# A change to a kernel

A Trainium2 kernel in raw Bass. Each change is traced through the code before it is run; then its result is given, and at the end why.

## The inputs

From the reference program:

~~~python
D_MODEL = 1024
BATCH = 1
SEQ = 512
DEPTH = 1
DEC_BATCH = 8
DEC_SEQ = 1
PAST_LEN = 4096
PAGE_SIZE = 128
A_WIDTH = D_MODEL
A_GROUPS = 8
A_GROUP_DIM = A_WIDTH // A_GROUPS
A_CHUNK = 128
B_DK = 128
B_DV = 128
B_HEADS = D_MODEL // B_DV
B_QK = B_HEADS * B_DK
B_V = B_HEADS * B_DV
C_QKV = 2 * B_QK + B_V
B_CONV = 4
B_CHUNK = 64
N_MEM = 256
M_HEADS = 4
M_HEAD_DIM = D_MODEL // M_HEADS
M_Q = M_HEADS * M_HEAD_DIM
N_GROUPS = 4
EXP_PER_GROUP = 8
N_EXPERTS = N_GROUPS * EXP_PER_GROUP
TOP_K = 2
D_EXPERT = 512
EPS = 1e-6
PROJ_SIZES = (A_WIDTH, A_WIDTH, C_QKV, B_V, B_HEADS, B_HEADS, M_Q, 3 * D_MODEL)
PROJ_WIDTH = 2 * A_WIDTH + C_QKV + B_V + 2 * B_HEADS + M_Q + 3 * D_MODEL
kernel_name = 'hybrid_gmlp_gdn_memxattn_hiermoe_step'
F32 = jnp.float32
~~~

The reference program's inputs, by name, type and shape:

~~~text
x_prompt: float32 [1, 512, 1024]
x_sample: float32 [8, 1, 1024]
mem_prompt: float32 [1, 256, 1024]
cache_mem_k: float32 [1, 8, 256, 4, 256]
cache_mem_v: float32 [1, 8, 256, 4, 256]
state_gdn: float32 [1, 8, 8, 128, 128]
state_conv: float32 [1, 8, 3, 3072]
norm_mix: float32 [1, 1024]
w_in: float32 [1, 1024, 10256]
b_gate: float32 [1, 3072]
w_s: float32 [1, 8, 128, 128]
b_s: float32 [1, 8, 128]
norm_a_v: float32 [1, 1024]
w_conv: float32 [1, 4, 3072]
a_log: float32 [1, 8]
dt_bias: float32 [1, 8]
norm_gdn_out: float32 [1, 128]
norm_mem: float32 [1, 1024]
w_mem_kv: float32 [1, 1024, 2048]
w_o: float32 [1, 1024, 1024]
norm_ffn: float32 [1, 1024]
w_router_group: float32 [1, 1024, 4]
b_router_group: float32 [1, 4]
w_router_expert: float32 [1, 1024, 32]
b_router_expert: float32 [1, 32]
w_exp_gate: float32 [1, 4, 8, 1024, 512]
w_exp_up: float32 [1, 4, 8, 1024, 512]
w_exp_down: float32 [1, 4, 8, 512, 1024]
norm_final: float32 [1024]
~~~

## The kernel

This version passes the check below. Parts that the changes do not touch are left out, as marked.

~~~python
from contextlib import ExitStack
import numpy as np
import concourse.bass as bass
from concourse import mybir
F32 = mybir.dt.float32
F32R = mybir.dt.float32r
BF16 = mybir.dt.bfloat16
I32 = mybir.dt.int32
ALU = mybir.AluOpType
ACT = mybir.ActivationFunctionType
AX = mybir.AxisListType
D = 1024
SEQ = 512
NS = 8
T = SEQ + NS
HALF = T // 2
KD = D // 128
NM = 256
NH = 8
MH = 4
CH = 128
NCH = SEQ // CH
BLK = 256
NG, EPG = 4, 8
NE = NG * EPG
DE = 512
CAP = 64
TT, NT = 104, 5
EPS = 1e-6
NPAIR = NE // 2
SC = 2 * KD
BLOCKS = [("av", 4), ("au", 4), ("mk", 4), ("mv", 4), ("ga", 4), ("qm", 4), ("gb", 4), ("z", 4),
          ("gc", 4), ("qkv", 12), ("wo", 4)]
BLOCK_KIND = [name for name, n in BLOCKS for _ in range(n)]
FIRST_BLOCK = {name: BLOCK_KIND.index(name) for name, _ in BLOCKS}
NBLK = len(BLOCK_KIND)
WO_BLOCK = FIRST_BLOCK["wo"]
WO_TILE = 2 * WO_BLOCK
QKV_TILE = 2 * FIRST_BLOCK["qkv"]
CONST = {}
# ... lines 41 to 47 stand in the diff
NCONST = _at
PARAM = {}
# ... lines 50 to 56 left out
def make_constants():
    c = np.zeros((128, NCONST), np.float32)
    p, f = np.arange(128)[:, None], np.arange(128)[None, :]
    def put(name, value):
        a, b = CONST[name]
        c[:, a:b] = value
# ... lines 63 to 69 left out
    put("merge", np.concatenate([below(s) for s in (2, 4, 8, 16, 32, 64)], axis=1))
    put("slots", np.arange(CAP))
    put("rounds", CAP * np.arange(1, 9))
# ... lines 73 to 78 stand in the diff
    return c
def make_schedule():
    after = {}
    def put(j, *events):
        after.setdefault(j, []).extend(events)
# ... lines 84 to 136 left out
def build_step(nc, a, o):
    ctx = ExitStack()
    with ctx:
        def sem(name):
            return ctx.enter_context(nc.semaphore(name))
# ... lines 142 to 151 left out
        def place(name, shape, region, off=0, dt=F32):
            return nc.alloc_sbuf_tensor_at(name, shape, dt, offset=base + 4 * (words[region] + off))
        def fixed(name, shape, dt=F32):
# ... lines 155 to 160 left out
        consts = fixed("consts", [128, NCONST])
        params = fixed("params", [128, NPARAM])
        rstd = fixed("rstd", [128, T])
# ... lines 164 to 180 left out
        n_rounds = fixed("n_rounds", [1, 8], I32)
        def const(name, rows=128):
            x, y = CONST[name]
            return consts[0:rows, x:y]
        def param(name, i=None, n=1):
            x, y = PARAM[name]
            return params[:, x:y] if i is None else params[:, x + i:x + i + n]
# ... lines 188 to 208 left out
        x1 = place("x1", [128, KD, T], "M")
# ... lines 210 to 212 left out
        h2 = place("h2", [128, KD, T], "ZG")
        ht_h = place("ht_h", [128, KD, T], "HT", 0, F32R)
# ... lines 215 to 225 stand in the diff
        xpad = [place(f"xpad{i}", [128, 528], "CQ", i * 528) for i in range(2)]
        cacc = [place(f"cacc{i}", [128, T], "CQ", 1056 + i * T) for i in range(2)]
        cvs = place("cvs", [128, 24, 4, NS], "CQ", 2112)
        cvs_sum = place("cvs_sum", [128, 24, NS], "CQ", 2880)
        s_rows = place("s_rows", [128, 2, 1024], "CQ", 0)
        s_kq = place("s_kq", [128, NS, 32], "MKV", 3336)
        s_sv = place("s_sv", [128, 2, NH, NS], "CQ", 2048)
# ... lines 233 to 238 stand in the diff
        ext = place("ext", [128, 24, 4, NS], "MKV", 1024)
        convp = place("convp", [128, 24, 3], "MKV", 1792)
# ... lines 241 to 250 left out
        k_tok = place("k_tok", [NS, NH, 128], "RAW")
        u_tok = place("u_tok", [NS, NH, 128], "RAW", 1024)
        u_diag = [place(f"u_diag{i}", [NS, NS, 128], "RAW", 2048 + 1024 * i) for i in range(2)]
# ... lines 254 to 260 stand in the diff
        moe_at = [0]
        def moe_buf(name, shape, dt=F32):
            t = place(name, shape, "MKV", 864 + moe_at[0], dt)
            moe_at[0] += (int(np.prod(shape[1:])) // (2 if dt == BF16 else 1) + 7) // 8 * 8
            assert moe_at[0] <= 4096 - 864
            return t
# ... lines 267 to 271 left out
        oh2 = moe_buf("oh2", [TT, NT, EPG])
        w8 = moe_buf("w8", [TT, NT, EPG])
        prod32 = moe_buf("prod32", [TT, NT, NG, EPG])
        comb = moe_buf("comb", [TT, NT, NE])
# ... lines 276 to 282 stand in the diff
        zoff = [0]
        def moe_z(name, shape, dt=F32):
            t = place(name, shape, "ZG", zoff[0], dt)
# ... lines 286 to 302 stand in the diff
                for h in range(2)]
        const_in = sem("const_in")
# ... lines 305 to 308 left out
        tile_mm = sem("tile_mm")
        psum_free = [sem(f"psum_free{i}") for i in range(3)]
        tile_act = sem("tile_act")
        sq_ready, rstd_ready = sem("sq_ready"), sem("rstd_ready")
# ... lines 313 to 321 left out
        out_mem, out_av, out_conv, out_st, out_y = (sem(n) for n in
# ... lines 323 to 337 left out
        delta_act = [sem(f"delta_act{i}") for i in range(2)]
        st_zero = sem("st_zero")
# ... lines 340 to 360 stand in the diff
        act_chain = sem("act_chain")
        block = ctx.enter_context(nc.Block())
# ... lines 363 to 373 left out
        def _(sp):
# ... lines 375 to 379 left out
            def load_kv(n):
                if n >= 4:
                    sp.wait_ge(kv_used, n - 3)
                src = a["cache_k"][n] if n < NS else a["cache_v"][n - NS]
                sp.dma_start(kv_ring[:, n % 4, :], src).then_inc(kv_loaded[n % 4], 16)
            def pair(w, e, n):
                return a[w][bass.ds(e, n)].rearrange("o p (k n) -> p o k n", o=n, n=DE if w != "w_down" else D)
            def load_pair(e, used=None):
                if used is not None:
                    sp.wait_ge(gate_mm, used)
# ... lines 390 to 410 left out
            for ev in SCHEDULE:
# ... lines 412 to 443 left out
                elif ev[0] == "conv_s":
# ... lines 445 to 448 left out
                    sp.wait_ge(tile_mm, WO_TILE)
# ... lines 450 to 474 left out
            sp.wait_ge(rounds_set, 1)
            rounds = sp.value_load(n_rounds[0:1, 0:1], min_val=1, max_val=9)
            with sp.If(rounds > 1):
# ... lines 478 to 487 stand in the diff
            sp.wait_ge(out_conv, 32)
            sp.wait_ge(out_s0, 16)
        @block.tensor
        def _(pe):
            mm = nc.tensor.matmul
# ... lines 493 to 496 left out
            def sum_rows(out, src, ready, base_count, n, start=0):
                for k in range(KD):
                    pe.wait_ge(ready, base_count + k + 1)
                    for hf in range(2):
                        w = n // 2
                        last = mm(out[:, hf, 0:w], const("ones"), src[:, k, hf * w:(hf + 1) * w],
                                  start=(k == 0), stop=(k == KD - 1))
                return last
            def tile(j):
# ... lines 506 to 529 left out
                cs = slice(i * 128, (i + 1) * 128)
# ... lines 531 to 551 left out
            def delta(c):
# ... lines 553 to 573 left out
                        last = nc.tensor.transpose(out[:, u, :], src(4 * hh + u, u), const("ident"))
# ... lines 575 to 660 left out
                                lambda h, u: dl[hh][10][:, u, :])
                each("wk", wk)
# ... lines 663 to 732 stand in the diff
                    cs = slice(hf * 512, (hf + 1) * 512)
                    for f in range(DE // 128):
                        last = two(pp[2][:, hf, :], act_t[:, f, :], e_down[0][:, f, cs], e_down[1][:, f, cs],
                                   f == 0, f == DE // 128 - 1)
                    last.then_inc(y_mm, 1)
            pe.wait_ge(const_in, 32)
            for ev in SCHEDULE:
# ... lines 740 to 742 left out
                elif e == "x_sumsq":
                    begin(ev)
                    sum_rows(side, x_sq, sq_ready, 0, T).then_inc(side_mm, 1)
                elif e == "m_sumsq":
                    begin(ev)
                    sum_rows(side, mem_sq, sq_ready, 8, NM).then_inc(side_mm, 1)
                elif e == "a_sumsq":
                    begin(ev)
                    sum_rows(side, a_sq, a_sq_ready, 0, T).then_inc(side_mm, 1)
# ... lines 752 to 903 left out
                elif e in ("sd_ktok", "sd_utok"):
# ... lines 905 to 907 left out
                    for h in range(NH):
                        src = s_u[:, h, :] if e == "sd_utok" else qkv[:, NH + h, SEQ:T]
# ... lines 910 to 946 left out
                elif e == "f_sum":
# ... lines 948 to 953 left out
                    if k == KD - 1:
                        last.then_inc(fin_mm, 1)
                elif e == "router":
                    pe.wait_ge(wr_split, 1)
                    pe.wait_ge(h_lo, 32)
                    narrow(pp[0][0:NG + NE], w_r_h, w_r_l, hr_h, hr_l).then_inc(router_mm, 1)
                    pe.wait_ge(lg_t_ready, 1)
                    for t in range(NT):
                        last = nc.tensor.transpose(pp[0][0:TT, 0, t * (NG + NE):(t + 1) * (NG + NE)],
                                                   lg_t[:, t * TT:(t + 1) * TT],
                                                   const("ident", NG + NE)[:, 0:NG + NE])
                    last.then_inc(logits_mm, 1)
# ... lines 966 to 972 stand in the diff
                            last = nc.tensor.transpose(
                                pp[1 + t % 3][0:TT, k // 4, (k % 4) * 128:(k % 4 + 1) * 128],
                                h2[:, k, t * TT:(t + 1) * TT], const("ident"))
                        last.then_inc(ht_mm, 1)
                elif e == "rank":
# ... lines 978 to 983 left out
                    for s in range(NT):
                        last = mm(pp[0][:, 1, 160:160 + NE], ones_b[:], hit[:, s, :],
# ... lines 986 to 1003 stand in the diff
            chain = [0]
            def link(ins):
                chain[0] += 1
                ins.then_inc(act_chain, 1)
                act.wait_ge(act_chain, chain[0])
            def split_hi(b):
                act.wait_ge(raw_loaded[b % 2], 16 * (b // 2 + 1))
                if b >= 2:
                    act.wait_ge(tile_mm, 2 * (b - 1))
                fn(w_h[b % 2][:], raw[b % 2][:], ACT.Copy).then_inc(hi_ready, 1)
            def squares(dst, src, done):
                for k in range(KD):
                    fn(dst[:, k, :], src[:, k, :], ACT.Square).then_inc(done, 1)
            def root_mean(ps, n, w):
                dst = rstd[:, 0:w].rearrange("p (a n) -> p a n", a=2)
                link(fn(dst, ps[:, :, 0:w // 2], ACT.Ln, bias=const("eps"), scale=1.0 / n))
                return fn(rstd[:, 0:w], rstd[:, 0:w], ACT.Exp, scale=-0.5)
            def tile(j):
# ... lines 1022 to 1028 left out
                if what in ("av", "au"):
                    act.wait_ge(tile_mm, j + 1)
                    dst = av if what == "av" else au
                    fn(whole(dst[:, t, :]), ps, ACT.Gelu_apprx_tanh).then_inc(psum_free[j % 3], 1)
                elif what in ("ga", "gc"):
                    act.wait_ge(tile_mm, j + 1)
# ... lines 1035 to 1059 left out
            for ev in SCHEDULE:
# ... lines 1061 to 1161 left out
                elif e == "delta":
# ... lines 1163 to 1171 left out
                    for hh in range(2):
                        wp(hh, "turn_k")
                        for step, w_, dst in (("kb", dec_kb, 5), ("kd", dec_kd, 6)):
                            for u in range(4):
                                last = fn(dl[hh][dst][:, u, :], bank[hh][0][:, u, :], ACT.Copy,
                                          scale=w_[:, c, 4 * hh + u:4 * hh + u + 1])
                            last.then_inc(delta_act[hh], 1)
                        wp(hh, "turn_v")
                        for u in range(4):
                            last = fn(dl[hh][7][:, u, :], bank[hh][1][:, u, :], ACT.Copy,
                                      scale=beta[:, c, 4 * hh + u:4 * hh + u + 1])
# ... lines 1183 to 1192 left out
                elif e == "o_sum":
# ... lines 1194 to 1203 left out
                    link(fn(orn[:].rearrange("p (a n) -> p a n", a=2), pp[0][0:16, :, 0:HALF], ACT.Ln,
                            bias=const("eps", 16), scale=1.0 / 128))
                    fn(orn[:], orn[:], ACT.Exp, scale=-0.5).then_inc(on_rows, 1)
# ... lines 1207 to 1210 left out
                elif e == "m_split":
                    for k in range(KD):
                        act.wait_ge(on_done, k + 1)
                        fn(ht_h[:, k, :], mrg[:, k, :], ACT.Copy).then_inc(h_hi, 1)
                    act.wait_ge(wr_loaded, 16)
                    fn(w_r_h[:], w_r[:], ACT.Copy).then_inc(wr_hi, 1)
                elif e == "f_sum":
                    k = ev[1]
                    act.wait_ge(x1_ready, k + 1)
                    fn(h2[:, k, :], x1[:, k, :], ACT.Square).then_inc(sq_ready, 1)
                elif e == "f_sumsq":
                    nc.scalar.preload_act_table_set("natural_log_exp_and_others")
                    act.wait_ge(fin_mm, 1)
                    root_mean(pp[3], D, T).then_inc(rstd_ready, 1)
                    for k in range(KD):
                        act.wait_ge(h_norm, 16 + k + 1)
                        fn(hr_h[:, k, :], h2[:, k, :], ACT.Copy).then_inc(h_hi, 1)
                elif e == "router":
                    act.wait_ge(router_mm, 1)
                    fn(lg_t[:].rearrange("p (a n) -> p a n", a=2), pp[0][0:NG + NE, :, 0:HALF], ACT.Copy)\
                        .then_inc(lg_t_ready, 1)
                    act.wait_ge(lg_ready, 1)
# ... lines 1233 to 1254 stand in the diff
                            for j in range(2):
# ... lines 1256 to 1280 stand in the diff
            pool.wait_ge(const_in, 32)
            for ev in SCHEDULE:
                e = ev[0]
                if e == "tile":
# ... lines 1285 to 1290 left out
                    elif what == "gc":
                        out_of_psum(pool, j)
                        tt(mrg[:, t, :], mrg[:, t, :], qc[:, t, :], ALU.add).then_inc(gc_added, 1)
# ... lines 1294 to 1309 left out
                elif e == "x_sumsq":
                    pool.wait_ge(ws_loaded, 32)
                    tt(ws_t[:], ws_t[:], const("triu").rearrange("p (o n) -> p o n", o=1)
                       .to_broadcast([128, NH, CH]), ALU.mult).then_inc(ws_masked, 1)
                elif e == "ba":
                    pool.wait_ge(wba_hi, 1)
                    tt(w_ba_l[:], w_ba[:], w_ba_h[:].bitcast(F32), ALU.subtract).then_inc(wba_split, 1)
                elif e == "sd_outer":
# ... lines 1318 to 1320 left out
                    tt(s0[:, h, :, :], s0[:, h, :, :], s_bc[:, 1, :, h:h + 1].to_broadcast([128, NS, 128]),
                       ALU.mult).then_inc(sd_dec, 1)
# ... lines 1323 to 1328 stand in the diff
            ts_ = nc.vector.tensor_scalar
            stt = nc.vector.scalar_tensor_tensor
            copy = nc.vector.tensor_copy
            chain = [0]
            def link(ins):
                chain[0] += 1
                ins.then_inc(dve_chain, 1)
                dve.wait_ge(dve_chain, chain[0])
            def weights_lo(b):
                dve.wait_ge(hi_ready, b + 1)
                tt(w_l[b % 2][:], raw[b % 2][:], w_h[b % 2][:].bitcast(F32), ALU.subtract).then_inc(lo_ready, 1)
            def normed(dst, src, gain, n, done):
                for k in range(KD):
                    stt(dst[:, k, :], src[:, k, :], param(gain, k), rstd[:, 0:n], ALU.mult, ALU.mult)\
                        .then_inc(done, 1)
# ... lines 1344 to 1352 left out
            def split_lo(lo, hi, src, at):
                for k in range(KD):
                    dve.wait_ge(h_hi, at + k + 1)
                    tt(lo[:, k, :], src[:, k, :], hi[:, k, :].bitcast(F32), ALU.subtract).then_inc(h_lo, 1)
# ... lines 1357 to 1399 left out
            for ev in SCHEDULE:
# ... lines 1401 to 1665 left out
                elif e == "router":
# ... lines 1667 to 1693 left out
                    tt(r8[:, :, 4:8, 1], gl, wide(g_top, 4), ALU.subtract).then_inc(lg_ready, 1)
# ... lines 1695 to 1705 left out
                    o4 = one4.rearrange("p t (g o) -> p t g o", o=1).to_broadcast([TT, NT, NG, EPG])
                    def over_groups(x):
                        return x[:].rearrange("p t (o x) -> p t o x", o=1).to_broadcast([TT, NT, NG, EPG])
# ... lines 1709 to 1727 stand in the diff
                             hit[:], ALU.add, ALU.mult))
                    link(ts_(rank[:, :, 0:NE], rank[:, :, 0:NE], -1.0, None, ALU.add))
                    link(ts_(rank[:, :, NE:NE + 2], rank[:, :, 0:2], -float(CAP), None, ALU.add))
                    link(nc.vector.tensor_reduce(cnt[:, 0:1], pp[0][:, 1, 160:160 + NE], AX.X, ALU.max))
# ... lines 1732 to 1796 stand in the diff
    from concourse.bass_utils import run_bass_kernel_spmd as _run
# ... lines 1798 to 1806 left out
    part = {n: w_in[:, edge[i]:edge[i + 1]] for i, n in
# ... lines 1808 to 1820 left out
        axis=1)
    def rows(w, n):
        return w.reshape(NE, n, 128, -1).transpose(0, 2, 1, 3).reshape(NE, 128, -1)
# ... lines 1824 to 1858 left out
~~~

## The check

Each version is built for the chip and then run in the instruction-level simulator with its race detector on. The run must end, and the outputs must be finite and agree with the reference within bounds. A version can fail by a data race, a semaphore race, a deadlock, NaN or inf, wrong values, a read of memory that it has not written, or a refusal by the build. The simulator fills memory that was never written with NaN and refuses most reads of bytes that still belong to an earlier tile.

## Change 1, to the kernel above

~~~diff
--- before.py
+++ after.py
@@ -41,7 +41,7 @@
 _at = 0
 for _n, _w in [("ident", 128), ("ones", 128), ("triu", 128), ("strict", 128), ("first_t", 128),
                ("merge", 6 * 128), ("slots", CAP), ("rounds", 8), ("desc4", 4), ("desc8", 8),
-               ("eps", 1),
+               ("eps", 1), ("tok_hi", NT), ("tok_lo", NT),
                ("pick", 31), ("q_scale", 1), ("q_scale_all", 1)]:
     CONST[_n] = (_at, _at + _w)
     _at += _w
@@ -73,6 +73,9 @@
     put("desc4", np.arange(4, 0, -1))
     put("desc8", np.arange(8, 0, -1))
     put("eps", EPS)
+    tok = np.arange(128)[:, None] + TT * np.arange(NT)[None, :] + 1
+    put("tok_hi", tok // 256 * 256)
+    put("tok_lo", tok % 256)
     put("pick", np.arange(31) == 15)
     put("q_scale", np.where(p < NH, -0.5 * np.log(128.0), 0.0))
     put("q_scale_all", -0.5 * np.log(128.0))
@@ -215,11 +218,9 @@
         ht_l = place("ht_l", [128, KD, T], "HT", 8 * T, F32R)
         dl = [[place(f"dl{h}_{n}", [128, 4, 128], "HT", (11 * h + n) * 512) for n in range(11)]
               for h in range(2)]
-        h2p = [place(f"h2p{i}", [TT, NT, D], "HT", i * NT * D // 2, BF16) for i in range(3)]
-        h2r = [place(f"h2r{i}", [TT, D], "HT", 3 * NT * D // 2 + i * D) for i in range(2)]
-        lg_t = place("lg_t", [NG + NE, T], "HT", 3 * NT * D // 2 + 2 * D)
-        y_hi = place("y_hi", [128, D], "HT", 3 * NT * D // 2 + 2 * D, F32R)
-        y_lo = place("y_lo", [128, D], "HT", 3 * NT * D // 2 + 3 * D, F32R)
+        h2_tok = place("h2_tok", [TT, NT, D], "HT")
+        xg = [place(f"xg{i}", [128, D], "HT", NT * D + i * D) for i in range(2)]
+        lg_t = place("lg_t", [NG + NE, T], "HT", NT * D + 2 * D)
         mem = place("mem", [128, KD, NM], "CQ")
         mem_sq = place("mem_sq", [128, KD, NM], "CQ", 2048)
         qc = place("qc", [128, KD, T], "CQ")
@@ -233,6 +234,7 @@
         l2sq = [place(f"l2sq{i}", [128, SEQ], "CQ", 3072 + i * SEQ) for i in range(2)]
         osq = [place(f"osq{i}", [128, T], "HT", (8 + i) * T) for i in range(4)]
         x_res = place("x_res", [128, KD, T], "CQ")
+        y_sb = [place(f"y_sb{i}", [128, D], "CQ", i * D) for i in range(2)]
         mk = place("mk", [128, KD, NM], "MKV")
         mv = place("mv", [128, 2, D], "MKV", 2048)
         st = place("st", [128, NH, 128], "MKV")
@@ -254,7 +256,8 @@
         s0 = place("s0", [128, NH, NS, 128], "SPL")
         hr_h = place("hr_h", [128, KD, T], "RAW", 0, F32R)
         hr_l = place("hr_l", [128, KD, T], "RAW", KD * T, F32R)
-        fsq = place("fsq", [128, KD, T], "RA")
+        fsq = [place(f"fsq{i}", [128, KD, TT], "RAW", KD * TT * i) for i in range(2)]
+        yt = place("yt", [TT, NT, 2, D], "RA")
         e_gate = place("e_gate", [128, 2, KD, DE], "RA")
         e_up = place("e_up", [128, 2, KD, DE], "RAW")
         e_down = [place("e_down0", [128, DE // 128, D], "RA", 8192), place("e_down1", [128, DE // 128, D], "RAW", 8192)]
@@ -276,7 +279,7 @@
         strict_b = moe_buf("strict_b", [TT, TT], BF16)
         ones_b = moe_buf("ones_b", [TT, 128], BF16)
         hit = moe_buf("hit", [TT, NT, NE], BF16)
-        comb3 = moe_buf("comb3", [TT, NT, NE, 3], BF16)
+        vals = moe_buf("vals", [TT, NT, NE + 2, 6], BF16)
         comb_r = moe_buf("comb_r", [TT, NT, NE])
         rank = moe_buf("rank", [TT, NT, NE + 2])
         cnt = moe_buf("cnt", [128, NE + 16])
@@ -286,17 +289,19 @@
             zoff[0] += (int(np.prod(shape[1:])) // (2 if dt == BF16 else 1) + 7) // 8 * 8
             assert zoff[0] <= 8 * T, name
             return t
-        sel = [moe_z(f"sel{i}", [TT, NT, 2, CAP], BF16) for i in range(2)]
+        sel = moe_z("sel", [TT, NT, 2, CAP], BF16)
         xt = moe_z("xt", [128, KD, 128])
         sg = moe_z("sg", [128, DE])
         act_r = moe_z("act_r", [128, DE])
         act_t = moe_z("act_t", [128, DE // 128, 128])
-        slot_w = moe_z("slot_w", [128, 8])
-        pair_w = moe_z("pair_w", [TT, NT, 2, 3], BF16)
-        ident_b = moe_z("ident_b", [128, 128], BF16)
-        sel_t = [moe_z("sel_t0", [128, T], F32R),
-                 place("sel_t1", [128, T], "HT", 3 * NT * D // 2 + 4 * D, F32R)]
-        fill = moe_z("fill", [1, 8])
+        slot_w = [moe_z(f"slot_w{i}", [128, 1]) for i in range(2)]
+        slot_v = moe_z("slot_v", [128, 6])
+        slot_n = moe_z("slot_n", [128, 4])
+        rows_of = [moe_z(f"rows_of{i}", [128, 2], I32) for i in range(2)]
+        pair_v = moe_z("pair_v", [TT, NT, 2, 6], BF16)
+        fill = moe_z("fill", [128, 16])
+        h2_rows = nc.dram_tensor("h2_rows", (T, D), F32).ap()
+        y_rows = nc.dram_tensor("y_rows", (2 * T, D), F32).ap()
         pp = [ctx.enter_context(nc.psum_tensor(f"pp{i}", [128, 2, 512], F32)) for i in range(4)]
         side = pp[3]
         bank = [[pp[2 * h + i // 2][:, i % 2, :].rearrange("p (u n) -> p u n", u=4) for i in range(4)]
@@ -340,21 +345,22 @@
         xres_loaded, wr_loaded, wr_hi, wr_split = (sem(n) for n in
                                                    ("xres_loaded", "wr_loaded", "wr_hi", "wr_split"))
         x1_ready = sem("x1_ready")
-        router_mm, ht_mm, ht_hi, ht_lo = sem("router_mm"), sem("ht_mm"), sem("ht_hi"), sem("ht_lo")
+        router_mm, ht_mm, ht_out, h2_stored = sem("router_mm"), sem("ht_mm"), sem("ht_out"), sem("h2_stored")
         lg_ready, lg_exp, hit_ready, rank_mm, rounds_set = (sem(n) for n in (
             "lg_ready", "lg_exp", "hit_ready", "rank_mm", "rounds_set"))
         eg_loaded, eu_loaded = sem("eg_loaded"), sem("eu_loaded")
         ed_loaded = [sem(f"ed_loaded{i}") for i in range(2)]
-        sc_free = sem("sc_free")
-        sel_ready, pair_w_ready, gather_mm, xt_ready = (sem(n) for n in ("sel_ready", "pair_w_ready",
-                                                                         "gather_mm", "xt_ready"))
-        slot_w_ready, y_hi_ready = sem("slot_w_ready"), sem("y_hi_ready")
+        sel_ready, rows_mm, rows_ready = sem("sel_ready"), sem("rows_mm"), sem("rows_ready")
+        xg_loaded = [sem(f"xg_loaded{i}") for i in range(2)]
+        xt_mm, xt_ready = sem("xt_mm"), sem("xt_ready")
         gate_mm, gu_mm, silu_done, act_ready = (sem(n) for n in ("gate_mm", "up_mm", "silu_done", "act_ready"))
-        at_mm, at_out, y_mm, y_out = (sem(n) for n in ("act_turned_mm", "act_turned_out", "y_mm", "y_out"))
-        selt_mm, selt_out, sc_mm = (sem(n) for n in ("sel_turned_mm", "sel_turned_out", "sc_mm"))
+        at_mm, at_out, y_mm = sem("act_turned_mm"), sem("act_turned_out"), sem("y_mm")
+        y_act, y_dve = sem("y_left_half"), sem("y_right_half")
+        y_stored, y_free, xg_clear = sem("y_stored"), sem("y_free"), sem("xg_clear")
+        yt_loaded = [sem(f"yt_loaded{i}") for i in range(NT)]
+        y_sum, yt_mm, x2_ready = sem("y_sum"), sem("y_turned_mm"), sem("x2_ready")
         lg_t_ready, logits_mm = sem("lg_t_ready"), sem("logits_mm")
         sd_rows, sd_rows_out = sem("sd_rows"), sem("sd_rows_out")
-        ht_part, ht_mid = sem("ht_part"), sem("ht_mid")
         fin_mm, fin_sq, fin_done, rank_moved = (sem(n) for n in (
             "fin_mm", "fin_sq", "fin_done", "rank_moved"))
         dve_chain = sem("dve_chain")
@@ -478,10 +484,16 @@
                 with sp.Fori(1, rounds) as r:
                     with sp.Fori(0, NPAIR) as p:
                         load_pair(p * 2, r * NPAIR + p)
-            for k in range(KD):
-                sp.wait_ge(fin_done, k + 1)
-                sp.dma_start(o["y"][:, k * T:(k + 1) * T], x1[:, k, :]).then_inc(out_y, 16)
-            sp.wait_ge(out_y, 16 * KD)
+            sp.wait_ge(y_mm, rounds * (2 * NPAIR))
+            sp.wait_ge(y_free, rounds * NPAIR + 2)
+            for t in range(NT):
+                sp.dma_start(yt[:, t, :, :], y_rows.rearrange("(c t p) n -> t p c n", c=2, t=NT)[t])\
+                    .then_inc(yt_loaded[t], 16)
+            for t in range(NT):
+                sp.wait_ge(fin_done, t + 1)
+                sp.dma_start(o["y"].rearrange("p (k n) -> p k n", k=KD)[:, :, t * TT:(t + 1) * TT],
+                             x1[:, :, t * TT:(t + 1) * TT]).then_inc(out_y, 16)
+            sp.wait_ge(out_y, 16 * NT)
             sp.wait_ge(out_mem, 32)
             sp.wait_ge(out_av, 16)
             sp.wait_ge(out_st, 16)
@@ -663,70 +675,47 @@
                 each("uu", uu)
                 each("oo", oo)
                 each("ss", ss)
-            def gather(n, j):
+            def slot_rows(n):
                 pe.wait_ge(sel_ready, n + 1)
+                for t in range(NT):
+                    last = mm(pp[3][:, 0, 0:12], sel[:, t, :, :].rearrange("p a n -> p (a n)"),
+                              pair_v[:, t, :, :].rearrange("p a n -> p (a n)"), start=(t == 0), stop=(t == NT - 1))
+                last.then_inc(rows_mm, 1)
+            def turn_tokens(i, count):
+                pe.wait_ge(xg_loaded[i], count)
                 for k in range(KD):
-                    i = 0
-                    for t in range(NT):
-                        for src in h2p:
-                            last = mm(pp[0][:, k // 4, (k % 4) * 128:(k % 4 + 1) * 128],
-                                      src[:, t, k * 128:(k + 1) * 128], sel[j][:, t, :, :],
-                                      start=(i == 0), stop=(i == 3 * NT - 1))
-                            i += 1
-                last.then_inc(gather_mm, 1)
-            def scatter(n, j, s0_, s1_):
-                for s in range(s0_, s1_):
-                    dc, hf = s // 2, s % 2
-                    pe.wait_ge(sc_free, n * SC + s + 1)
-                    for part in (y_hi, y_lo):
-                        last = mm(pp[3][:, s % 2, 0:HALF], part[:, dc * 128:(dc + 1) * 128],
-                                  sel_t[1 - j][:, hf * HALF:(hf + 1) * HALF],
-                                  start=(part is y_hi), stop=(part is y_lo))
-                    last.then_inc(sc_mm, 1)
+                    last = nc.tensor.transpose(pp[0][:, k // 4, (k % 4) * 128:(k % 4 + 1) * 128],
+                                               xg[i][:, k * 128:(k + 1) * 128], const("ident"))
+                last.then_inc(xt_mm, 1)
             def two(out, lhs, w0, w1, start, stop):
                 for i, w in enumerate((w0, w1)):
                     rows = slice(i * CAP, (i + 1) * CAP)
                     last = mm(out[rows], lhs[:, rows], w, start=start, stop=stop, skip_group_check=True)
                 return last
-            def experts(n, j):
+            def experts(q, j):
+                n = q * 2 + j
                 pe.wait_ge(xt_ready, n + 1)
                 pe.wait_ge(eg_loaded, (n + 1) * 16)
                 for k in range(KD):
                     last = two(pp[1][:, 0, :], xt[:, k, :], e_gate[:, 0, k, :], e_gate[:, 1, k, :],
                                k == 0, k == KD - 1)
-                    if k == KD - 1:
-                        last.then_inc(gate_mm, 1)
-                    if k == 2:
-                        pe.wait_ge(y_out, n + 1)
-                    if k >= 3:
-                        scatter(n, j, k - 3, k - 2)
+                last.then_inc(gate_mm, 1)
+                pe.wait_ge(rows_ready, n + 1)
+                slot_rows(n + 1)
                 pe.wait_ge(eu_loaded, (n + 1) * 16)
                 for k in range(KD):
                     last = two(pp[1][:, 1, :], xt[:, k, :], e_up[:, 0, k, :], e_up[:, 1, k, :],
                                k == 0, k == KD - 1)
-                    if k == KD - 1:
-                        last.then_inc(gu_mm, 1)
-                    scatter(n, j, KD - 3 + k, KD - 2 + k)
-                pe.wait_ge(pair_w_ready, n + 1)
-                pe.wait_ge(silu_done, n + 1)
-                for t in range(NT):
-                    one = sel[j][:, t, :, :].rearrange("p a n -> p (a n)")
-                    mm(pp[1][:, 0, 0:6], one, pair_w[:, t, :, :].rearrange("p a n -> p (a n)"),
-                       start=(t == 0), stop=(t == NT - 1))
-                for t in range(NT):
-                    one = sel[j][:, t, :, :].rearrange("p a n -> p (a n)")
-                    dst = pp[2][:, 0, t * TT:(t + 1) * TT] if t < 4 else pp[2][:, 1, 0:TT]
-                    last = mm(dst, one, ident_b[0:TT, 0:TT], start=True, stop=True)
-                last.then_inc(selt_mm, 1)
-                gather(n + 1, 1 - j)
+                last.then_inc(gu_mm, 1)
+                turn_tokens(1 - j, (q + 1 + j) * 16)
                 pe.wait_ge(act_ready, n + 1)
                 for f in range(DE // 128):
-                    last = nc.tensor.transpose(pp[1][:, 0, f * 128:(f + 1) * 128], act_r[:, f * 128:(f + 1) * 128],
+                    last = nc.tensor.transpose(pp[3][:, 1, f * 128:(f + 1) * 128], act_r[:, f * 128:(f + 1) * 128],
                                                const("ident"))
                 last.then_inc(at_mm, 1)
-                scatter(n, j, SC - 3, SC)
                 pe.wait_ge(at_out, n + 1)
-                pe.wait_ge(selt_out, n + 1)
+                pe.wait_ge(y_act, n + 1)
+                pe.wait_ge(y_dve, n + 1)
                 for i in range(2):
                     pe.wait_ge(ed_loaded[i], (n + 1) * 16)
                 for hf in range(2):
@@ -966,7 +955,7 @@
                 elif e == "h_turn":
                     for t in range(ev[1], ev[2]):
                         if t >= 3:
-                            pe.wait_ge(ht_lo, t - 2)
+                            pe.wait_ge(ht_out, t - 2)
                         for k in range(KD):
                             if t == 0:
                                 pe.wait_ge(h_norm, 16 + k + 1)
@@ -986,18 +975,29 @@
                                   start=(s == 0), stop=(s == NT - 1))
                     last.then_inc(rank_mm, 1)
                 elif e == "moe":
-                    pe.wait_ge(ht_lo, NT)
+                    pe.wait_ge(ht_out, NT)
                     pe.wait_ge(rounds_set, 1)
                     rounds = pe.value_load(n_rounds[0:1, 0:1], min_val=1, max_val=9)
-                    gather(0, 0)
+                    slot_rows(0)
+                    turn_tokens(0, 16)
                     with pe.Fori(0, rounds) as r:
                         with pe.Fori(0, NPAIR // 2) as p:
                             for j in range(2):
-                                experts((r * (NPAIR // 2) + p) * 2 + j, j)
-                    pe.wait_ge(y_out, rounds * NPAIR + 1)
-                    scatter(rounds * NPAIR, 0, 0, SC)
+                                experts(r * (NPAIR // 2) + p, j)
                 elif e == "final":
-                    sum_rows(pp[0], fsq, fin_sq, 0, T).then_inc(fin_mm, 1)
+                    for t in range(NT):
+                        pe.wait_ge(y_sum, t + 1)
+                        if t >= 2:
+                            pe.wait_ge(x2_ready, t - 1)
+                        for k in range(KD):
+                            last = nc.tensor.transpose(pp[t % 2][:, k // 4, (k % 4) * TT:(k % 4 + 1) * TT],
+                                                       yt[:, t, 0, k * 128:(k + 1) * 128], const("ident", TT)[:, 0:TT])
+                        last.then_inc(yt_mm, 1)
+                        pe.wait_ge(fin_sq, t + 1)
+                        for k in range(KD):
+                            last = mm(pp[2 + t % 2][:, 0, 0:TT], const("ones"), fsq[t % 2][:, k, :],
+                                      start=(k == 0), stop=(k == KD - 1))
+                        last.then_inc(fin_mm, 1)
         @block.scalar
         def _(act):
             fn = nc.scalar.activation
@@ -1233,22 +1233,17 @@
                     link(fn(r8[:, :, 4:8, 0], r8[:, :, 4:8, 1], ACT.Exp))
                     fn(r8[:, :, 0:1, 3], r8[:, :, 0:1, 2], ACT.Exp).then_inc(lg_exp, 1)
                 elif e == "h_turn":
-                    def middle(t):
-                        act.wait_ge(ht_part, t + 1)
-                        fn(h2p[1][:, t, :], h2r[t % 2][:], ACT.Copy).then_inc(ht_mid, 1)
                     for t in range(ev[1], ev[2]):
                         act.wait_ge(ht_mm, t + 1)
-                        fn(h2p[0][:, t, :].rearrange("p (a n) -> p a n", a=2), pp[1 + t % 3][0:TT], ACT.Copy)\
-                            .then_inc(ht_hi, 1)
-                        if t > ev[1]:
-                            middle(t - 1)
-                    middle(ev[2] - 1)
+                        fn(h2_tok[:, t, :].rearrange("p (a n) -> p a n", a=2), pp[1 + t % 3][0:TT], ACT.Copy)\
+                            .then_inc(ht_out, 1)
                 elif e == "moe":
                     act.wait_ge(rounds_set, 1)
                     rounds = act.value_load(n_rounds[0:1, 0:1], min_val=1, max_val=9)
                     def tokens(n):
-                        act.wait_ge(gather_mm, n + 1)
+                        act.wait_ge(xt_mm, n + 1)
                         fn(xt[:].rearrange("p (a k) n -> p a (k n)", a=2), pp[0][:], ACT.Copy).then_inc(xt_ready, 1)
+                    fn(fill[:, 0:1], const("eps"), ACT.Copy).then_inc(y_act, 1)
                     tokens(0)
                     with act.Fori(0, rounds) as r:
                         with act.Fori(0, NPAIR // 2) as p:
@@ -1256,25 +1251,26 @@
                                 n = (r * (NPAIR // 2) + p) * 2 + j
                                 act.wait_ge(gate_mm, n + 1)
                                 fn(sg[:], pp[1][:, 0, :], ACT.Silu).then_inc(silu_done, 1)
-                                act.wait_ge(selt_mm, n + 1)
-                                fn(sel_t[j][:, 0:4 * TT], pp[2][:, 0, 0:4 * TT], ACT.Copy)
-                                fn(sel_t[j][:, 4 * TT:T], pp[2][:, 1, 0:TT], ACT.Copy).then_inc(selt_out, 1)
                                 tokens(n + 1)
                                 act.wait_ge(at_mm, n + 1)
-                                fn(act_t[:].rearrange("p a n -> p (a n)"), pp[1][:, 0, :], ACT.Copy)\
+                                fn(act_t[:].rearrange("p a n -> p (a n)"), pp[3][:, 1, :], ACT.Copy)\
                                     .then_inc(at_out, 1)
-                                act.wait_ge(slot_w_ready, n + 1)
-                                for hf in range(2):
-                                    act.wait_ge(y_mm, n * 2 + hf + 1)
-                                    fn(y_hi[:, hf * 512:(hf + 1) * 512], pp[2][:, hf, :], ACT.Copy,
-                                       scale=slot_w[:, 0:1]).then_inc(y_hi_ready, 1)
+                                act.wait_ge(rows_ready, n + 1)
+                                act.wait_ge(y_free, n + 1)
+                                act.wait_ge(y_mm, n * 2 + 1)
+                                fn(y_sb[j][:, 0:512], pp[2][:, 0, :], ACT.Copy, scale=slot_w[j][:, 0:1])\
+                                    .then_inc(y_act, 1)
                 elif e == "final":
-                    for k in range(KD):
-                        act.wait_ge(sc_free, rounds * (NPAIR * SC) + 2 + 2 * (k + 1))
-                        fn(fsq[:, k, :], x1[:, k, :], ACT.Square).then_inc(fin_sq, 1)
                     nc.scalar.preload_act_table_set("natural_log_exp_and_others")
-                    act.wait_ge(fin_mm, 2)
-                    root_mean(pp[0], D, T).then_inc(rstd_ready, 1)
+                    for t in range(NT):
+                        act.wait_ge(x2_ready, t + 1)
+                        if t >= 2:
+                            act.wait_ge(fin_mm, t)
+                        fn(fsq[t % 2][:], x1[:, :, t * TT:(t + 1) * TT], ACT.Square).then_inc(fin_sq, 1)
+                        act.wait_ge(fin_mm, t + 2)
+                        rs = rstd[:, t * TT:(t + 1) * TT]
+                        link(fn(rs, pp[2 + t % 2][:, 0, 0:TT], ACT.Ln, bias=const("eps"), scale=1.0 / D))
+                        fn(rs, rs, ACT.Exp, scale=-0.5).then_inc(rstd_ready, 1)
         @block.gpsimd
         def _(pool):
             tt = nc.gpsimd.tensor_tensor
@@ -1323,6 +1319,43 @@
                 elif e == "m_split":
                     pool.wait_ge(wr_hi, 1)
                     tt(w_r_l[:], w_r[:], w_r_h[:].bitcast(F32), ALU.subtract).then_inc(wr_split, 1)
+                elif e == "moe":
+                    pool.wait_ge(tile_mm, 2 * NBLK)
+                    for i in range(2):
+                        nc.gpsimd.memset(xg[i][:], 0.0).then_inc(xg_clear, 1)
+                    for t in range(NT):
+                        pool.wait_ge(ht_out, t + 1)
+                        nc.gpsimd.dma_start(h2_rows[t * TT:(t + 1) * TT, :], h2_tok[:, t, :]).then_inc(h2_stored, 16)
+                    pool.wait_ge(rounds_set, 1)
+                    rounds = pool.value_load(n_rounds[0:1, 0:1], min_val=1, max_val=9)
+                    def fetch(i):
+                        nc.gpsimd.indirect_dma_start(
+                            xg[i][:], None, h2_rows, bass.IndirectOffsetOnAxis(rows_of[i][:, 0:1], 0),
+                            bounds_check=T - 1, oob_is_err=False).then_inc(xg_loaded[i], 16)
+                    def tick(i):
+                        return tt(fill[:, 4 + i:5 + i], fill[:, 3:4], fill[:, 3:4], ALU.mult)
+                    pool.wait_ge(xg_clear, 2)
+                    pool.wait_ge(h2_stored, 16 * NT)
+                    pool.wait_ge(rows_ready, 1)
+                    fetch(0)
+                    nc.gpsimd.memset(fill[:, 1:2], 0.0).then_inc(y_free, 1)
+                    nc.gpsimd.memset(fill[:, 3:4], 0.0).then_inc(y_free, 1)
+                    pool.wait_ge(y_free, 2)
+                    with pool.Fori(0, rounds) as r:
+                        with pool.Fori(0, NPAIR // 2) as p:
+                            for j in range(2):
+                                n = (r * (NPAIR // 2) + p) * 2 + j
+                                pool.wait_ge(rows_ready, n + 2)
+                                tick(3 * j)
+                                fetch(1 - j)
+                                pool.wait_ge(y_act, n + 2)
+                                pool.wait_ge(y_dve, n + 2)
+                                tick(3 * j + 1)
+                                nc.gpsimd.indirect_dma_start(
+                                    y_rows, bass.IndirectOffsetOnAxis(rows_of[j][:, 1:2], 0), y_sb[j][:], None,
+                                    bounds_check=2 * T - 1, oob_is_err=False).then_inc(y_stored, 16)
+                                pool.wait_ge(y_stored, (n + 1) * 16)
+                                tick(3 * j + 2).then_inc(y_free, 1)
         @block.vector
         def _(dve):
             tt = nc.vector.tensor_tensor
@@ -1709,19 +1742,19 @@
                     link(tt(comb[:].rearrange("p t (g x) -> p t g x", g=NG), over_groups(w8), o4, ALU.mult))
                     tt(hit[:].rearrange("p t (g x) -> p t g x", g=NG), over_groups(ing), o4, ALU.mult)\
                         .then_inc(hit_ready, 1)
-                elif e == "h_turn":
-                    def low(t):
-                        dve.wait_ge(ht_mid, t + 1)
-                        tt(h2p[2][:, t, :], h2r[t % 2][:], h2p[1][:, t, :], ALU.subtract).then_inc(ht_lo, 1)
-                    for t in range(ev[1], ev[2]):
-                        dve.wait_ge(ht_hi, t + 1)
-                        if t >= 2:
-                            dve.wait_ge(ht_lo, t - 1)
-                        tt(h2r[t % 2][:].rearrange("p (a n) -> p a n", a=2), pp[1 + t % 3][0:TT],
-                           h2p[0][:, t, :].rearrange("p (a n) -> p a n", a=2), ALU.subtract).then_inc(ht_part, 1)
-                        if t > ev[1]:
-                            low(t - 1)
-                    low(ev[2] - 1)
+                    link(tt(prod32[:], over_groups(oh2), o4, ALU.mult))
+                    def val(i, n=NE):
+                        return vals[:, :, 0:n, i:i + 1].rearrange("p t e o -> p t (e o)")
+                    def per_token(name):
+                        return const(name, TT).rearrange("p (t o) -> p t o", o=1).to_broadcast([TT, NT, NE])
+                    link(copy(val(0), comb[:]))
+                    link(tt(comb_r[:], comb[:], val(0), ALU.subtract))
+                    link(copy(val(1), comb_r[:]))
+                    tt(val(2), comb_r[:], val(1), ALU.subtract)
+                    copy(val(3), per_token("tok_hi"))
+                    copy(val(4), per_token("tok_lo"))
+                    link(ts_(val(5), prod32[:].rearrange("p t g x -> p t (g x)"), float(T), None, ALU.mult))
+                    copy(vals[:, :, NE:NE + 2, :], vals[:, :, 0:2, :])
                 elif e == "rank":
                     dve.wait_ge(rank_mm, 1)
                     link(stt(rank[:, :, 0:NE], pp[0][0:TT, 1, 0:NT * NE].rearrange("p (t n) -> p t n", t=NT), 1.0,
@@ -1732,65 +1765,66 @@
                     link(ts_(cnt[:, 8:16], const("rounds"), cnt[:, 0:1], None, ALU.is_lt))
                     link(nc.vector.tensor_reduce(cnt[:, 1:2], cnt[:, 8:16], AX.X, ALU.add))
                     ts_(n_rounds[0:1, 0:1], cnt[0:1, 1:2], 1.0, None, ALU.add).then_inc(rounds_set, 1)
-                    nc.vector.memset(fill[:, 0:1], 0.0).then_inc(sc_free, 2)
                 elif e == "moe":
                     dve.wait_ge(rounds_set, 1)
                     dve.wait_ge(ht_mm, NT)
                     rounds = dve.value_load(n_rounds[0:1, 0:1], min_val=1, max_val=9)
                     slots = const("slots", TT).rearrange("p (o a n) -> p o a n", o=1, a=1)\
                         .to_broadcast([TT, NT, 2, CAP])
-                    def one_hot(n, j, ex):
+                    def one_hot(ex):
                         at_ = rank[:, :, bass.ds(ex, 2)].rearrange("p t (e o) -> p t e o", o=1)
-                        tt(sel[j][:], slots, at_.to_broadcast([TT, NT, 2, CAP]), ALU.is_equal).then_inc(sel_ready, 1)
-                    def add_back(n, s0_, s1_):
-                        for s in range(s0_, s1_):
-                            dc, hf = s // 2, s % 2
-                            dve.wait_ge(sc_mm, n * SC + s + 1)
-                            xs = x1[:, dc, hf * HALF:(hf + 1) * HALF]
-                            tt(xs, pp[3][:, s % 2, 0:HALF], xs, ALU.add).then_inc(sc_free, 1)
-                    one_hot(0, 0, 0)
-                    copy(ident_b[:], const("ident"))
-                    c3 = [comb3[:, :, :, i:i + 1].rearrange("p t e o -> p t (e o)") for i in range(3)]
-                    link(copy(c3[0], comb[:]))
-                    link(tt(comb_r[:], comb[:], c3[0], ALU.subtract))
-                    link(copy(c3[1], comb_r[:]))
-                    link(tt(c3[2], comb_r[:], c3[1], ALU.subtract))
-                    for dst in (y_hi[:], y_lo[:], sel_t[1][:]):
-                        last = ts_(dst, consts[:, 0:dst.shape[1]], 0.0, None, ALU.mult)
-                    last.then_inc(y_out, 1)
+                        copy(pair_v[:], vals[:, :, bass.ds(ex, 2), :])
+                        tt(sel[:], slots, at_.to_broadcast([TT, NT, 2, CAP]), ALU.is_equal).then_inc(sel_ready, 1)
+                    def rows(n, j):
+                        dve.wait_ge(rows_mm, n + 1)
+                        for i in range(2):
+                            half = slice(i * CAP, (i + 1) * CAP)
+                            last = copy(slot_v[half, :], pp[3][half, 0, 6 * i:6 * i + 6])
+                        link(last)
+                        nc.vector.tensor_reduce(slot_w[j][:], slot_v[:, 0:3], AX.X, ALU.add)
+                        nc.vector.tensor_reduce(slot_n[:, 0:1], slot_v[:, 3:5], AX.X, ALU.add)
+                        link(nc.vector.tensor_reduce(slot_n[:, 1:2], slot_v[:, 3:6], AX.X, ALU.add))
+                        link(ts_(slot_n[:, 2:4], slot_n[:, 0:2], 0.0, 4096.0, ALU.is_equal, ALU.mult))
+                        stt(rows_of[j][:], slot_n[:, 0:2], -1.0, slot_n[:, 2:4], ALU.add, ALU.add)\
+                            .then_inc(rows_ready, 1)
+                    nc.vector.memset(fill[:, 2:3], 0.0).then_inc(y_dve, 1)
+                    one_hot(0)
+                    rows(0, 0)
                     with dve.Fori(0, rounds) as r:
                         with dve.Fori(0, NPAIR // 2) as p:
                             for j in range(2):
                                 n = (r * (NPAIR // 2) + p) * 2 + j
-                                ex = p * 4 + j * 2
-                                dve.wait_ge(gather_mm, n + 1)
-                                one_hot(n + 1, 1 - j, ex + 2)
-                                copy(pair_w[:], comb3[:, :, bass.ds(ex, 2), :]).then_inc(pair_w_ready, 1)
-                                add_back(n, 0, SC - 3)
-                                dve.wait_ge(selt_mm, n + 1)
-                                for i in range(2):
-                                    rows = slice(i * CAP, (i + 1) * CAP)
-                                    last = nc.vector.tensor_reduce(slot_w[rows, 0:1], pp[1][rows, 0, 3 * i:3 * i + 3],
-                                                                   AX.X, ALU.add)
-                                last.then_inc(slot_w_ready, 1)
+                                one_hot(p * 4 + j * 2 + 2)
+                                dve.wait_ge(y_act, n + 1)
+                                dve.wait_ge(y_free, n + 2)
+                                rows(n + 1, 1 - j)
                                 dve.wait_ge(silu_done, n + 1)
                                 dve.wait_ge(gu_mm, n + 1)
                                 tt(act_r[:], pp[1][:, 1, :], sg[:], ALU.mult).then_inc(act_ready, 1)
-                                add_back(n, SC - 3, SC)
-                                dve.wait_ge(slot_w_ready, n + 1)
-                                for hf in range(2):
-                                    dve.wait_ge(y_hi_ready, n * 2 + hf + 1)
-                                    cs = slice(hf * 512, (hf + 1) * 512)
-                                    last = stt(y_lo[:, cs], pp[2][:, hf, :], slot_w[:, 0:1], y_hi[:, cs].bitcast(F32),
-                                               ALU.mult, ALU.subtract)
-                                last.then_inc(y_out, 1)
+                                dve.wait_ge(y_mm, n * 2 + 2)
+                                ts_(y_sb[j][:, 512:], pp[2][:, 1, :], slot_w[j][:, 0:1], None, ALU.mult)\
+                                    .then_inc(y_dve, 1)
                         dve.wait_ge(sel_ready, (r + 1) * NPAIR + 1)
                         ts_(rank[:], rank[:], -float(CAP), None, ALU.add).then_inc(rank_moved, 1)
                         dve.wait_ge(rank_moved, r + 1)
-                    add_back(rounds * NPAIR, 0, SC)
                 elif e == "final":
-                    dve.wait_ge(rstd_ready, 2)
-                    normed(x1, x1, "norm_final", T, fin_done)
+                    for t in range(NT):
+                        dve.wait_ge(yt_loaded[t], 16)
+                        tt(yt[:, t, 0, :], yt[:, t, 0, :], yt[:, t, 1, :], ALU.add).then_inc(y_sum, 1)
+                        def finish(t):
+                            dve.wait_ge(rstd_ready, 2 + t)
+                            for k in range(KD):
+                                xs = x1[:, k, t * TT:(t + 1) * TT]
+                                last = stt(xs, xs, param("norm_final", k), rstd[:, t * TT:(t + 1) * TT],
+                                           ALU.mult, ALU.mult)
+                            last.then_inc(fin_done, 1)
+                        if t:
+                            finish(t - 1)
+                        dve.wait_ge(yt_mm, t + 1)
+                        xs = x1[:, :, t * TT:(t + 1) * TT].rearrange("p (a k) n -> p a k n", a=2)
+                        tt(xs, pp[t % 2][:, :, 0:4 * TT].rearrange("p a (k n) -> p a k n", k=4), xs, ALU.add)\
+                            .then_inc(x2_ready, 1)
+                    finish(NT - 1)
 def kernel(**inputs):
     import numpy as _np
     import concourse.bacc as _bacc
~~~

### Trace

1. Hunks in order.
   - Constants: `tok_hi`, `tok_lo`, `NT` columns each.
   - HT region: `h2_tok` at words 0–5120, `xg0` 5120–6144, `xg1` 6144–7168, `lg_t` from 7168.
   - CQ gains `y_sb`. `fsq` moves to RAW and `yt` goes to RA.
   - `comb3` becomes `vals`, `[TT,NT,NE+2,6]`.
   - ZG is re-laid and two DRAM tensors are added.
   - Semaphores are renamed. SP gets the `yt` loads and per-`t` output.
   - PE: `slot_rows`, `turn_tokens`, new `experts`, `h_turn` and `final`.
   - ACT: a single copy in `h_turn`, the left half of y, and a per-`t` final.
   - Pool gets a `moe` event with the indirect DMAs. DVE builds `vals` and `rows`, and gets a new final.

2. Space. ZG in words: sel 320, xt 1024, sg, act_r and act_t 1536, slot_w 16, slot_v 8, slot_n 8, rows_of 16, pair_v 32, fill 16. The sum is 2976, below 8T = 4160. `vals` needs 510 words, padded to 512, against 240 before. The printed `moe_buf` items total about 1500 of 3232; some allocations are left out, so the total cannot be formed. `yt` takes 10240 words of RA, where `e_down0` already reaches 12288.

3. Are the indices exact? Token + 1 is at most 520. `tok_hi` is 0, 256 or 512 and `tok_lo` at most 255, all exact in bf16. `float(T)` = 520 is a multiple of 4, the bf16 spacing above 512. Products with a 0/1 `sel` sum in fp32 PSUM. An empty slot gives 0, then `is_equal` and `mult` add 4096, so the index is 4095, above both T-1 and 2T-1, and is skipped. Its `slot_w` is 0 and `xg` was cleared to 0.0, so nothing non-finite comes from stale rows.

4. Which columns go to which partitions? The `slot_rows` output row is a*64+slot and the columns are e*6+i. `slot_v[half]` takes `6*i:6*i+6`, which is the matching pair member.

5. Does every row of `y_rows` get written? Row = token + T·(second choice). With TOP_K = 2, one row goes to each half, over all rounds. The lines that compute `oh2` and `ing` are left out. Given two distinct hits per token with `oh2` marking one of them, all 1040 rows are covered.

6. Is `vals` complete before its reads? Columns 0 to 5 are written, with `link` after `val(0)`, `comb_r`, `val(1)` and `val(5)`. Columns 32 and 33 are copied after the last link. Linked DVE operations in `rank` and the `rounds_set` wait lie between that and `one_hot(0)`. Whether every old MKV reader is done by `router` depends on unseen waits; `hit` and `comb` are written there too.

7. Could `xg` or `lg_t` land on live HT data? The `xg` memsets follow `pool.wait_ge(tile_mm, 2 * NBLK)`, after the last wo tile reads `ht_l`. `lg_t` at 7168 overlaps `ht_l`, but ACT writes it after `router_mm`, which follows those tiles on PE. Matmuls complete in program order, as the Trainium skill states for TensorE. `h2_tok` ends exactly where `xg0` begins.

8. ZG against `h2`. DVE waits `ht_mm` NT, ACT passes every `ht_mm` in `h_turn`, and Pool's `fill` writes follow `rows_ready` 1. The four engines touch different columns of `fill`.

9. First trip, n=0.
   - DVE does `one_hot(0)`, PE `slot_rows(0)`, DVE `rows(0,0)`. Pool `fetch(0)` follows `h2_stored` 80 and `xg_clear` 2, then `y_free` = 2.
   - PE turns xg[0] and ACT sets `xt_ready` 1. PE does gate, needs `rows_ready` 1, then `slot_rows(1)` with `sel_ready` 2.
   - DVE needs `y_act` 1 (from the fill copy) and `y_free` 2: met. `rows_ready` becomes 2, Pool fetches xg[1], PE waits (0+1+0)*16 = 16.
   - ACT's `tokens(1)` follows `xt_mm` 2, after the up matmuls that read `xt`. The y halves bring `y_act` and `y_dve` to 2, Pool stores, and `y_free` is 3. Nothing waits in a circle.

10. Middle, n=5 (q=2, j=1). PE waits xg[0] for (2+1+1)*16 = 64: fetches 0, 2, 4 and 6, four of them. `rows(6,0)` overwrites `rows_of[0]` and `slot_w[0]`, last used by n=4. It waits `y_free` 7, which is store 4 plus the base of 2, and `y_act` 6, which is left half 4. ACT rewrites `y_sb[1]` after `y_free` 6, which is store 3. All buffers are released by the right trip.

11. Is `xg[1-j]` overwritten while PE reads it? `fetch` for n+1 waits `rows_ready` n+2, which follows `slot_rows(n+1)`, after PE's wait on `xt_ready` n+1. The transposes of n, hence those of n-1, are done. This also keeps two fetches on one `xg_loaded` semaphore from overlapping. Stores are serialized by `y_stored`, waited in full each trip.

12. PSUM. `slot_rows(n+1)` waits `rows_ready` n+1 before reusing bank 0 of pp[3]. The act transposes moved to bank 1, freed by `at_out`. pp[0] is reused after `xt_ready`, and pp[1] after `act_ready` (DVE having waited `silu_done`). pp[2] halves wait `y_act` and `y_dve` n+1. Removing the scatter removed its banks' waits along with the traffic.

13. Last trip. DVE's `one_hot(32)` uses the NE columns, already shifted by CAP. `sel_ready` then reaches (r+1)*16+1, as waited before `rank` is reduced. One extra fetch and turn occur; ACT's final `tokens` consumes them before `at_out`, so pp[0] is free for `final`.

14. SP waits `y_mm` = rounds*32, two per trip over 16 trips, and `y_free` = rounds*16+2. So expert weights in RA and RAW are no longer read and all stores have landed before `yt` loads. Each `t` has its own `yt_loaded`.

15. Final, t=0: DVE sums, `yt_mm` 1, `x2_ready` 1, ACT squares, `fin_sq` 1, PE sum, `fin_mm` 2 (base 1 from `f_sum`), ACT waits t+2 = 2, `rstd_ready` 2, and `finish(0)` waits 2. The base of 1 agrees with the previous wait of 2.
    - t=1: DVE issues `y_sum` 2 before `finish(0)`, so PE is not blocked.
    - t=4: PE waits `x2_ready` 3 for pp[0]; ACT waits `fin_mm` 4, the sum of t=2, before reusing `fsq[0]`. `fin_sq` 5 follows Ln of t=3 on ACT, so pp[2] is free. SP waits `fin_done` 5 and `out_y` 80.

16. Legality. GpSimd touches only SBUF and DRAM, and indirect DMA belongs on GpSimd. PSUM writes are fp32. Each DVE instruction has at most one PSUM tensor input, and the SBUF pairs start at partition 0. The gathered and scattered offsets are I32 `[128,1]`. Ln, Exp and Square in the final are served by one table set or reloaded.

17. Weighing. No fault follows from the printed lines. The riskiest access is the rewrite of `rows_of[1-j]` and `slot_w[1-j]` near an indirect store; `dve.wait_ge(y_free, n + 2)` with `y_act` n+1 closes it. Residual doubt rests on unseen routing and MKV lines and on builder rules for indirect DMA. The forecast is a pass.

Verdict before the run: it passes the check (chance of passing: 77 in 100).

### Result

The version failed with a data race.

~~~text
RaceCondition: Single-core race (core 0)
READ(slot_v_200) without proper synchronization with prior op WRITE(slot_v_200) which is DVE instruction #752, but this READ is only synchronized with DVE instructions through #751.
Prior Instruction I-10448 : DVE TensorCopy wait:S[rows_mm]>=R[DVE_tmp_10444] out=[dt.float32@slot_v_200_set:[[6, 64], [1, 6]]] in=[dt.float32@pp3_set:[[1024, 64], [1, 6]]] 
Current Instruction I-10451 : DVE TensorReduce wait:S[dve_chain]>=140 out=[dt.float32@slot_w1_199_set:[[1, 128], [1, 1]]] in=[dt.float32@slot_v_200_set:[[6, 128], [1, 3]]] op=AluOpType.add axis=AxisListType.X 
~~~

## Trying a fix

The `TensorReduce` writing `slot_w1` reads `slot_v` after `dve_chain` >= 140, but, as the message puts it, this read is only synchronized with DVE instructions through #751. The `TensorCopy` that wrote half of `slot_v` is #752. `link` takes its target from the Python counter `chain[0]`, fixed when the kernel is built. The change calls `rows` inside the `Fori` loops, where each call contains three `link`s. From the second trip on, `dve_chain` has already passed 140, so the wait is met by earlier increments. All three links in `rows` have this slip; the ones ahead of the loops and ACT's links in `final` are unrolled and sound. A repair can make the targets grow with `n`. Call `n` makes increments 3n+1 to 3n+3, so a semaphore used only by `rows` gives exact counts.

~~~diff
--- before.py
+++ after.py
@@ -354,4 +354,5 @@
         xg_loaded = [sem(f"xg_loaded{i}") for i in range(2)]
         xt_mm, xt_ready = sem("xt_mm"), sem("xt_ready")
+        slot_chain = sem("slot_chain")
         gate_mm, gu_mm, silu_done, act_ready = (sem(n) for n in ("gate_mm", "up_mm", "silu_done", "act_ready"))
         at_mm, at_out, y_mm = sem("act_turned_mm"), sem("act_turned_out"), sem("y_mm")
@@ -1777,13 +1778,16 @@
                         tt(sel[:], slots, at_.to_broadcast([TT, NT, 2, CAP]), ALU.is_equal).then_inc(sel_ready, 1)
                     def rows(n, j):
+                        def step(ins, i):
+                            ins.then_inc(slot_chain, 1)
+                            dve.wait_ge(slot_chain, n * 3 + i)
                         dve.wait_ge(rows_mm, n + 1)
                         for i in range(2):
                             half = slice(i * CAP, (i + 1) * CAP)
                             last = copy(slot_v[half, :], pp[3][half, 0, 6 * i:6 * i + 6])
-                        link(last)
+                        step(last, 1)
                         nc.vector.tensor_reduce(slot_w[j][:], slot_v[:, 0:3], AX.X, ALU.add)
                         nc.vector.tensor_reduce(slot_n[:, 0:1], slot_v[:, 3:5], AX.X, ALU.add)
-                        link(nc.vector.tensor_reduce(slot_n[:, 1:2], slot_v[:, 3:6], AX.X, ALU.add))
-                        link(ts_(slot_n[:, 2:4], slot_n[:, 0:2], 0.0, 4096.0, ALU.is_equal, ALU.mult))
+                        step(nc.vector.tensor_reduce(slot_n[:, 1:2], slot_v[:, 3:6], AX.X, ALU.add), 2)
+                        step(ts_(slot_n[:, 2:4], slot_n[:, 0:2], 0.0, 4096.0, ALU.is_equal, ALU.mult), 3)
                         stt(rows_of[j][:], slot_n[:, 0:2], -1.0, slot_n[:, 2:4], ALU.add, ALU.add)\
                             .then_inc(rows_ready, 1)
~~~

Each trip now waits for the increment made by its own instruction: 1, 2 and 3 for the call before the loop, 4 to 6 for the first inside it, and so on. DVE runs in order, so the second copy's increment also covers the first. The patch adds one semaphore and a few register expressions, both likely to fit. The main risk is another race in a later trip or in `final` that this one hid. Chance of passing: 80 in 100.

The patched version passed the check.

The run confirms that targets growing with `n` close the reported race and that no other fault stood behind it under this check; the patched version was not run on a chip. The patch cures the fault and orders only what the three links were meant to order, at the price of one more semaphore. The waits with `+ 2` and `+ 3` were not tested apart from the first. Some `link` calls ahead of the loops stand in left-out lines, so that they are sound rests on the passing runs and not on printed code.

## Why change 1 failed

`chain[0] += 1` runs when code is emitted, so a `link` in a `Fori` body waits for a constant. Before the change, the loop's same-engine waits used runtime counts.

By the Trainium skill's VectorE page, DRAIN does not make a same-engine read-after-write safe. Its held-instruction model probably shields the reported pair, through the copy starting at partition 64. `ts_` and `stt`, reading `slot_n` from partition 0, lack that, so stale row indices are a real hazard.

The trace in hindsight. No step visited the three `link` calls in `rows`. Step 6 treated links only in the straight-line code. Steps 9 and 10 ran a first and a middle trip of the cross-engine semaphores, and step 10 concluded "All buffers are released by the right trip".

The unchecked assumption was that `link` orders DVE on every trip. Its printed definition and the call `rows(n + 1, 1 - j)` under `dve.Fori` were enough to refute it. The loop of the passing kernel gave a hint: it has no `link`, and its same-engine waits are `dve.wait_ge(slot_w_ready, n + 1)`, `dve.wait_ge(sel_ready, (r + 1) * NPAIR + 1)` and `dve.wait_ge(rank_moved, r + 1)`. The patched version returns to that form.

Step 8 says "four engines" touch `fill`; only ACT, Pool and DVE do. Step 17's "No fault follows from the printed lines" is false.

To carry over. When a change moves a helper that waits on a Python-side counter into a `Fori` body, run its threshold on the second trip: a constant already passed orders nothing. Check same-engine dependencies there, as well as cross-engine ones.
